# A change to a kernel

A Trainium2 kernel in raw Bass. Each change is traced through the code before it is run; then its result is given, and at the end why.

## The inputs

From the reference program:

~~~python
D_MODEL = 1024
BATCH = 1
SEQ = 512
DEPTH = 1
DEC_BATCH = 8
DEC_SEQ = 1
PAST_LEN = 256
PAGE_SIZE = 128
HEAD_DIM = 64
N_HEADS_A = 8
N_HEADS_B = 8
N_IDX_HEADS = 8
IDX_DIM = 64
TOPK_MAX = 256
D_FF = 4 * D_MODEL
Q_BLOCK = 128
FORGET_BIAS = 2.0
EPS = 1e-6
MASK_VALUE = -1e30
WIDTH_A = N_HEADS_A * HEAD_DIM
WIDTH_B = N_HEADS_B * HEAD_DIM
IN_SIZES = (WIDTH_A, WIDTH_A, WIDTH_A, WIDTH_B, WIDTH_B, WIDTH_B, N_IDX_HEADS * IDX_DIM, IDX_DIM, N_IDX_HEADS, N_HEADS_B, D_MODEL, D_MODEL)
D_IN = 3 * WIDTH_A + 3 * WIDTH_B + N_IDX_HEADS * IDX_DIM + IDX_DIM + N_IDX_HEADS + N_HEADS_B + 2 * D_MODEL
kernel_name = 'hybrid_dsa_fox_decode_step'
~~~

The reference program's inputs, by name, type and shape:

~~~text
x_prompt: float32 [1, 512, 1024]
x_sample: float32 [8, 1, 1024]
cache_k_a: float32 [1, 20, 128, 8, 64]
cache_v_a: float32 [1, 20, 128, 8, 64]
cache_k_idx: float32 [1, 20, 128, 64]
cache_k_b: float32 [1, 20, 128, 8, 64]
cache_v_b: float32 [1, 20, 128, 8, 64]
cache_logf_b: float32 [1, 20, 128, 8]
page_table: int32 [8, 2]
c_prompt: float32 [1, 1024]
c_sample: float32 [8, 1024]
w_ada: float32 [1, 1024, 6144]
b_ada: float32 [1, 6144]
g_norm1: float32 [1, 1024]
w_in: float32 [1, 1024, 5712]
b_forget: float32 [1, 8]
g_qa: float32 [1, 64]
g_ka: float32 [1, 64]
g_qb: float32 [1, 64]
g_kb: float32 [1, 64]
w_o_a: float32 [1, 512, 1024]
w_o_b: float32 [1, 512, 1024]
w_out: float32 [1, 1024, 1024]
g_norm2: float32 [1, 1024]
w_up: float32 [1, 1024, 4096]
w_down: float32 [1, 4096, 1024]
~~~

## The kernel

This version passes the check below. Parts that the changes do not touch are left out, as marked.

~~~python
from contextlib import ExitStack
import numpy as np
import concourse.bass as bass
from concourse import mybir
ALU = mybir.AluOpType
ACT = mybir.ActivationFunctionType
F32 = mybir.dt.float32
F32R = mybir.dt.float32r
I32 = mybir.dt.int32
AX_X = mybir.AxisListType.X
P = 128
DM = 1024
# ... lines 13 to 16 left out
H = 8
HD = 64
NCH = DM // P
QB = SEQ // P
PAGE = 128
NPAGE = 2
PAST = PAGE * NPAGE
L = PAST + 1
TOPK_P = 128
TOPK_S = L // 4
# ... lines 27 to 31 left out
SLOPES = [2.0 ** (-8.0 * (h + 1) / H) for h in range(H)]
QA, KA, VA, QBC, KBC, VBC, QI, KI, WI, FL, GA, GB = np.cumsum(
    [0, 512, 512, 512, 512, 512, 512, 512, 64, 8, 8, 1024]).tolist()
# ... lines 35 to 45 stand in the diff
T_WO = T_GATE + 2 * NCH
T_ADA = T_WO + NCH
T_OUT = T_ADA + 32 - N_ADA
T_MLP = T_OUT + NCH
RAW = 4
# ... lines 51 to 60 stand in the diff
    return p // 4, p % 4
def pair_tile(p, kd):
    return T_PAIR + [(q, kind, k) for q, _, kind, k in STREAM].index((p, "w", kd))
def ada_tile(i):
    if T_ADA <= i < T_OUT:
        return N_ADA + i - T_ADA
# ... lines 67 to 75 stand in the diff
    if i == T_SMALL:
        return 3
# ... lines 78 to 83 left out
def landed_value(i):
    return 16 * sum(dma_count(j) for j in range(i % RAW, i + 1, RAW))
def par(i):
    return 0 if i < T_GATE + 4 else i % 2
def act_evac_value(i, half):
    return 2 * i + half + 1
def layer(nc, a):
    ctx = ExitStack()
    with ctx:
# ... lines 93 to 96 left out
        def sb(name, shape, dt=F32, at=None):
            size = int(np.prod(shape[1:])) * 4
            size += -size % 32
            if at is None:
                at = place["at"]
# ... lines 102 to 108 left out
        cmask = new("cmask", [P, P])
# ... lines 110 to 138 left out
        tok = new("tok", [P, 2, SEQ])
# ... lines 140 to 142 left out
        v_tok = new("v_tok", [P, 2, QB, P])
# ... lines 144 to 146 left out
        fbc = new("fbc", [P, 2, 2, SEQ])
        fd_at = place["at"]
        fdiag = new("fdiag", [P, 2, SEQ])
# ... lines 150 to 176 left out
        dist_s, _, at = sb("dist_s", [NS, L], F32, dist_at)
        assert at <= lg_at
        gate, _, rows_at = sb("gate", [P, 2 * NCH, T], F32, base)
        kv1, _, at = sb("kv1", [P, NPAGE, SEQ], F32, lg_at)
        prod0, _, at = sb("prod0", [P, NPAGE, SEQ], F32, at)
        prod1, _, at = sb("prod1", [P, NPAGE, SEQ], F32, at)
        ptz, _, at = sb("ptz", [P, 2 * NPAGE, 9 * NS * H], F32, at)
        qbc1, _, at = sb("qbc1", [P, SEQ], F32, at)
        lgs, _, at = sb("lgs", [P, 2, NPAGE, NS * H], F32, at)
        assert at <= pt_at + 4 * 4096, (at, pt_at)
        rows_l, _, at = sb("rows_l", [64, 2, L], F32, rows_at)
        rows_f, _, at = sb("rows_f", [64, L], F32, at)
        pself, _, at = sb("pself", [64, 2, H], F32, at)
        qbc0, _, at = sb("qbc0", [P, SEQ], F32, at)
# ... lines 191 to 193 left out
        om, _, at = sb("om", [64, 2, SEQ], F32, kv0_at)
# ... lines 195 to 212 left out
        ada, _, e1 = sb("ada", [P, 2, NCH, SEQ], F32, o_at)
# ... lines 214 to 219 left out
        bank = [ctx.enter_context(nc.psum_tensor(f"bank{i}", [P, SEQ], F32)) for i in range(8)]
        negf_d = nc.dram_tensor("negf_d", (H, SEQ), F32).ap()
# ... lines 222 to 227 left out
        fbc_landed = [sem("fbc_landed0"), sem("fbc_landed1")]
# ... lines 229 to 252 left out
        act_evac = sem("act_evac")
# ... lines 254 to 259 left out
        tok_ready = sem("tok_ready")
        tok_read = sem("tok_read")
        v_ready = sem("v_ready")
# ... lines 263 to 265 left out
        lg_ready = sem("lg_ready")
# ... lines 267 to 270 left out
        pv_done = sem("pv_done")
# ... lines 272 to 274 left out
        idx_relu = sem("idx_relu")
        idx_sum = sem("idx_sum")
        sel_ready = sem("sel_ready")
        sm_ready = sem("sm_ready")
# ... lines 279 to 285 left out
        side_read = sem("side_read")
# ... lines 287 to 329 left out
        k_stored = sem("k_stored")
        v_stored = sem("v_stored")
# ... lines 332 to 334 left out
        def tile_dmas(i):
            dst = raw[:, i % RAW]
# ... lines 337 to 356 left out
            elif i < T_ADA:
                m = i - T_WO
                return [(dst[:, 0:4], wob_v[:, :, m * P:(m + 1) * P]), (dst[:, 4:8], woa_v[:, :, m * P:(m + 1) * P])]
            else:
                m = i - T_OUT
                return [(dst, wout_v[:, :, m * P:(m + 1) * P])]
            return [(dst, w_in_v[:, :, col:col + P])]
# ... lines 364 to 368 left out
        wup_v = a["w_up"][0].rearrange("(k p) n -> p k n", p=P)
        wdn_v = a["w_down"][0].rearrange("(k p) n -> p k n", p=P)
# ... lines 371 to 376 stand in the diff
            return 16 * (NPAGE + 1) * (n // 2 + 1)
        block = ctx.enter_context(nc.Block())
        @block.sync
        def _(sp):
            def small(dst, src):
                sp.dma_start(dst, src).then_inc(small_landed, 16)
# ... lines 383 to 390 left out
            small(gk_row[:, 0, :], a["g_kb"][0].partition_broadcast(P))
# ... lines 392 to 398 left out
            for b in range(2):
                sp.dma_start(ada[:, b], ada_v[:, :, b * SEQ:(b + 1) * SEQ]).then_inc(ada_landed[b], 16)
            for b in range(2, ADA_BLOCKS):
                sp.wait_ge(mod_done, b - 1)
                sp.dma_start(ada[:, b % 2], ada_v[:, :, b * SEQ:(b + 1) * SEQ]).then_inc(ada_landed[b % 2], 16)
            def load(i):
                if i == T_SMALL:
                    sp.wait_ge(zeroed, 1)
                if i >= RAW:
                    sp.wait_ge(lo_ready, i - RAW + 1)
                for dst, src in tile_dmas(i):
                    sp.dma_start(dst, src).then_inc(raw_landed[i % RAW], 16)
# ... lines 411 to 415 left out
            sp.dma_start(negf_d, lf[ROW_FL:ROW_FL + H, 1, 0:SEQ]).then_inc(negf_stored, 16)
# ... lines 417 to 431 left out
            def sample_stores(m):
                ts = [ts_b, ts_a][m]
                sp.wait_ge(ts_norm, 2 * m + 2)
                sp.wait_ge(side_read, [9, 13][m])
# ... lines 436 to 469 stand in the diff
                for pg in range(NPAGE):
                    sp.dma_start(dst[:, pg, :], a[which + "ba"[m]][0, bass.ds(pages[b * NPAGE + pg], 1)].rearrange("o p h d -> p (o h d)"))\
                        .then_inc(landed, 16)
            def load_keys(n):
# ... lines 474 to 476 left out
                sp.dma_start(qbc[n % 2][:, :], q_d[n // NS, n % NS].partition_broadcast(P)).then_inc(kv_landed[n % 2], 16)
            def load_values(v):
                if v < 2:
                    sp.wait_ge([prod_dve, prod_pool][v], NS)
                elif v < 4:
                    sp.wait_ge(prod_used, 2 * NS - 3 + v)
                else:
                    sp.wait_ge(pv_used, v - 3)
# ... lines 485 to 492 stand in the diff
                if i == T_GATE + 8:
                    sample_stores(1)
                    sp.wait_ge(q_stored, 32)
                    sp.wait_ge(o_lo_ready, N_PAIRS)
# ... lines 497 to 530 left out
            sp.wait_ge(k_stored, 16 * N_PAIRS)
            sp.wait_ge(v_stored, 16 * N_PAIRS)
        @block.gpsimd
        def _(pool):
            steps = [0]
            def link(ins):
                steps[0] += 1
                ins.then_inc(pool_self, 1)
                pool.wait_ge(pool_self, steps[0])
# ... lines 540 to 572 left out
            def power(n):
                pool.wait_ge(ms_tok, n + 1)
                if n >= 1:
                    pool.wait_ge(tok_read, n)
# ... lines 577 to 580 left out
            for p in range(N_PAIRS):
                if p == 0:
                    power(0)
                    for qb in range(1, QB):
# ... lines 585 to 592 left out
                    power(2 * p + 1)
                if p == 5:
# ... lines 595 to 600 stand in the diff
                sample_power(n)
            pool.wait_ge(o_lo_ready, N_PAIRS)
            pool.memset(ptz[:, :, :], 0.0).then_inc(s_consts, 1)
            for n in range(1, 2 * NS, 2):
# ... lines 605 to 607 left out
                pool.tensor_tensor(prod1[:, :, :], kv1[:, :, :], qbc1[:, :].unsqueeze(1).to_broadcast([P, NPAGE, SEQ]), ALU.mult)\
                    .then_inc(prod_pool, 1)
        @block.tensor
        def _(pe):
# ... lines 612 to 661 left out
            def project(i, half):
# ... lines 663 to 666 left out
                if ada_tile(i - 1) is not None:
                    pe.wait_ge(act_evac, 2 * i)
                    if half == 1:
                        pe.wait_ge(mod_ready, ADA_BLOCKS + (ada_tile(i - 1) + 1) // 2)
                elif i >= 1:
                    before = i - 1 if par(i - 1) == par(i) else i - 2
                    pe.wait_ge(act_evac, act_evac_value(before, half))
# ... lines 674 to 676 left out
            def ada_product(i, bk):
# ... lines 678 to 680 left out
                if n % 2 == 0 and i != T_ADA:
                    pe.wait_ge(act_evac, evacuated(i))
# ... lines 683 to 692 left out
            def ada_turn(i, bk):
                n = ada_tile(i) // 2
                pe.wait_ge(act_evac, evacuated(i + 1))
                pe.wait_ge(mod_ready, ADA_BLOCKS + n)
                for u in range(2):
                    last = tr(bk[:, 18 * u:18 * u + 18], mod_row2[:, n % 2, u * P:(u + 1) * P], ident[0:18, 0:18])
                last.then_inc(mod_turned, 1)
            def scores(U):
                p, hh, qb = U // 8, U // 4 % 2, U % 4
                if U >= 2:
                    pe.wait_ge(lg_ready, U - 1)
                if U % 8 == 0:
                    pe.wait_ge(back_read, 2 * p + 2)
                mm(bank[4 + U % 2][:, 0:width(qb)], q_pad[:, p % 2, hh, qb * P:(qb + 1) * P],
                   k_fm[:, p % 2, 0:width(qb)], start=True, stop=True).then_inc(s_done, 1)
            def turn_probs(U):
                qb = U % 4
                pe.wait_ge(p_ready, U + 1)
                if U >= 1:
                    pe.wait_ge(pt_ready, U)
                for kb in range(qb + 1):
                    last = tr(bank[6][:, kb * P:(kb + 1) * P], lg[:, U % 3, kb * P:(kb + 1) * P], ident[:, :])
                last.then_inc(pt_done, 1)
            def values(p, hh):
                pe.wait_ge(pt_ready, 8 * p + 4 * hh + 4)
                pe.wait_ge(v_ready, p + 1)
                if p >= 1:
                    pe.wait_ge(o_lo_ready, p)
                for kb in range(QB):
                    last = mm(bank[7][64 * hh:64 * hh + 64, kb * P:SEQ], v_tok[:, p % 2, kb, 64 * hh:64 * hh + 64],
                              p_t[:, hh, kb, kb * P:SEQ], start=kb == 0, stop=kb == QB - 1)
                last.then_inc(pv_done, 1)
            def to_tokens(p, kd):
                pe.wait_ge(act_evac, act_evac_value(pair_tile(p, kd), 1))
                if kd == 0:
                    if p == 0:
# ... lines 729 to 739 stand in the diff
            def to_features(p, kd):
                pe.wait_ge(tok_read if kd == 0 else tok_ready, 2 * p + 1 if kd == 0 else p + 1)
                if p == 0 and kd == 0:
                    pe.wait_ge(smt_ready, 1)
                if 2 * p + kd >= 1:
                    pe.wait_ge(back_read, 2 * p + kd)
                for t in range(QB):
                    last = tr(bank[3][:, t * P:(t + 1) * P], tok[:, kd, t * P:(t + 1) * P], ident[:, :])
                last.then_inc(back_done, 1)
            def index_scores(n):
                qb, h = 1 + n // H, n % H
                if n >= 2:
                    pe.wait_ge(idx_relu, n - 1)
                mm(bank[4 + n % 2][:, 0:width(qb)], q_idx[:, h, qb * P:(qb + 1) * P], ki2[:, 0:width(qb)],
                   start=True, stop=True).then_inc(idx_done, 1)
            def side_step(e):
# ... lines 756 to 764 stand in the diff
                        last = tr(bk[:, q * P:(q + 1) * P], ki_pg[:, 4 * e + q].rearrange("p a d -> p (a d)"), ident[:, :])
                elif e == 4:
                    pe.wait_ge(side_read, 4)
# ... lines 768 to 771 left out
                elif e == 5:
# ... lines 773 to 782 left out
            for i in range(T_PAIR):
                project(i, 0)
                project(i, 1)
                if i == 2:
                    pe.wait_ge(sm_ready, 3)
# ... lines 788 to 833 stand in the diff
            def turn_rows():
                pe.wait_ge(prod_used, 2 * NS)
                pe.wait_ge(side_read, len(SIDE))
# ... lines 837 to 866 left out
            pe.wait_ge(o_hi_ready, N_PAIRS)
            pe.wait_ge(o_lo_ready, N_PAIRS)
# ... lines 869 to 887 left out
            pe.wait_ge(act_evac, act_evac_value(T_WO - 1, 1))
# ... lines 889 to 947 left out
        def _(act):
            A = nc.scalar.activation
            steps = [0]
            def link(ins):
                steps[0] += 1
                ins.then_inc(act_self, 1)
                act.wait_ge(act_self, steps[0])
# ... lines 955 to 987 left out
            def round_w(i):
                act.wait_ge(raw_landed[i % RAW], landed_value(i))
                if i >= SPL:
                    act.wait_ge(proj_done, 2 * (i - SPL + 1))
                A(w_hi[:, i % SPL], raw[:, i % RAW], ACT.Copy).then_inc(hi_ready, 1)
            def keep_samples(i, b, chunk):
                A(z_s[:, chunk, :], bank[b][:, HALF - NS:HALF], ACT.Copy)
            def store_z(p, kd, half):
# ... lines 996 to 998 left out
                if half == 0:
                    if p >= 1:
                        act.wait_ge(tok_done, 3 * (p - 1) + kd + 1)
                    A(z[:, kd, 0:HALF], bank[0][:, 0:HALF], ACT.Copy).then_inc(act_evac, 1)
                else:
                    A(z[:, kd, HALF:SEQ], bank[1][:, 0:SEQ - HALF], ACT.Copy)
                    A(z_s[:, 12 * m + 4 * kd + c, :], bank[1][:, SEQ - HALF:HALF], ACT.Copy).then_inc(act_evac, 1)
            def store_gate(i, j, half):
                act.wait_ge(proj_done, 2 * i + half + 1)
                if j < 3:
                    act.wait_ge(k_stored, 16 * N_PAIRS)
                A(gate[:, j, half * HALF:(half + 1) * HALF], bank[half + 4 * par(i)][:, 0:HALF], ACT.Copy).then_inc(act_evac, 1)
            def exps(U):
                w = width(U % 4)
                act.wait_ge(lg_ready, U + 1)
                A(lg[:, U % 3, 0:w], lg[:, U % 3, 0:w], ACT.Exp, bias=stat[:, 8 + U % 8:9 + U % 8],
                  accum_out=stat[:, 16 + U % 8:17 + U % 8]).then_inc(e_ready, 1)
            def store_pt(U):
                p, hh, qb = U // 8, U // 4 % 2, U % 4
                act.wait_ge(pt_done, U + 1)
                if p >= 1:
                    act.wait_ge(pv_done, 2 * (p - 1) + hh + 1)
                A(p_t[:, hh, 0:qb + 1, qb * P:(qb + 1) * P], bank[6][:, 0:width(qb)].rearrange("p (k c) -> p k c", k=qb + 1),
                  ACT.Copy).then_inc(pt_ready, 1)
            def square_tok(p, kd):
                act.wait_ge(tok_done, 3 * p + kd + 1)
                if 2 * p + kd >= 1:
                    act.wait_ge(ms_tok, 2 * p + kd)
                A(sq[:, :], bank[2][:, :], ACT.Square).then_inc(tok_sq, 1)
            def store_back(p, kd):
                m = pair_mixer(p)[0]
# ... lines 1030 to 1037 left out
                else:
                    A(k_fm[:, p % 2, :], bank[3][:, :], ACT.Copy).then_inc(back_read, 1)
            def store_v(p):
# ... lines 1041 to 1046 stand in the diff
                A(o_hi[:, p, 0:SEQ], bank[7][:, :], ACT.Copy).then_inc(o_hi_ready, 1)
            def relu_scores(n):
                w = width(1 + n // H)
                act.wait_ge(idx_done, n + 1)
                if n >= 2:
                    act.wait_ge(idx_sum, n - 1)
                if n < 2:
                    act.wait_ge(smt_done, 1)
                A(rbuf[:, n % 2, 0:w], bank[4 + n % 2][:, 0:w], ACT.Relu).then_inc(idx_relu, 1)
            def ada_rows(i, bk):
                n = ada_tile(i) // 2
                act.wait_ge(proj_done, 2 * (i + 1))
                act.wait_ge(mod_turned, ADA_BLOCKS + n - 1)
                A(mod_row2[:, n % 2, :], bk[0:18, 0:2 * P], ACT.Copy).then_inc(act_evac, 4)
            def side_store(e):
# ... lines 1062 to 1071 left out
                ins.then_inc(side_read, 1)
            round_w(0)
            round_w(1)
            for i in range(T_PAIR):
                for half in range(2):
                    act.wait_ge(proj_done, 2 * i + half + 1)
                    lo, hi = half * HALF, min(half * HALF + HALF, SEQ)
                    if i == T_SMALL:
                        A(zsm[:, half * HALF:(half + 1) * HALF], bank[half][:, 0:HALF], ACT.Copy).then_inc(act_evac, 1)
# ... lines 1081 to 1088 left out
                    last.then_inc(act_evac, 1)
                round_w(i + 2)
                if i == 1:
                    act.wait_ge(sm_ready, 1)
                    rows = slice(ROW_FL, ROW_FL + H)
                    link(A(lf[rows, 2, :], lf[rows, 1, :], ACT.Exp, scale=-1.0))
                    A(lf[rows, 3, :], lf[rows, 2, :], ACT.Ln, bias=1.0).then_inc(lf_step, 1)
                if i == 3:
# ... lines 1097 to 1140 stand in the diff
                    A(rows_l[:, m, :], rows_l[:, m, :], ACT.Exp, bias=col64[:, 2 + m:3 + m],
                      accum_out=col64[:, 4 + m:5 + m]).then_inc(rows_e, 1)
# ... lines 1143 to 1148 left out
            for i in range(T_GATE + 3, T_WO):
# ... lines 1150 to 1153 left out
                for half in range(2):
                    store_gate(i, i - T_GATE, half)
                round_w(i + 2)
            for j in range(2 * NCH):
                if j == 0:
                    act.wait_ge(act_evac, act_evac_value(T_WO - 1, 1))
# ... lines 1160 to 1179 left out
            def round_loop(i, it):
                act.wait_ge(raw_landed[i % RAW], it * 16 + landed_value(i))
                act.wait_ge(proj_done, it * 8 + 2 * (i - SPL + 1))
                A(w_hi[:, i % SPL], raw[:, i % RAW], ACT.Copy).then_inc(hi_ready, 1)
            def up_tile(q, b, it):
                n = 32 * q + 2 * b
                for half in range(2):
# ... lines 1187 to 1189 left out
                    A(u_f[:, 2 * (b % 2) + half, :], bank[half + 4 * ((T_MLP + b) % 2)][:, 0:HALF], ACT.Relu).then_inc(act_evac, 1)
# ... lines 1191 to 1214 left out
            for j in range(0, NCH, 2):
                act.wait_ge(y_done, j + 1)
                A(y_tok[:, :, j * P:(j + 1) * P], bank[j % 4][:, :].rearrange("p (t c) -> p t c", t=QB), ACT.Copy).then_inc(y_act, 1)
# ... lines 1218 to 1221 left out
        def _(dve):
            steps = [0]
            def link(ins):
                steps[0] += 1
                ins.then_inc(dve_self, 1)
                dve.wait_ge(dve_self, steps[0])
# ... lines 1228 to 1253 left out
            def mod_pair(i, bk):
                n = ada_tile(i) // 2
                at = slice(4 * ADA_BLOCKS + 2 * n, 4 * ADA_BLOCKS + 2 * n + 2)
                turned = bk[:, 0:36].rearrange("p (u c) -> p u c", u=2)
                dve.wait_ge(mod_turned, ADA_BLOCKS + n + 1)
                link(dve.tensor_tensor(mod_t[:, at, :], turned[:, :, 0:9], vec_t[:, at].unsqueeze(2).to_broadcast([P, 2, 9]), ALU.add))
                dve.tensor_tensor(mod_t[:, at, :], mod_t[:, at, :], turned[:, :, 9:18], ALU.add).then_inc(mod_ready, 1)
# ... lines 1261 to 1286 left out
            def rest_w(i):
                dve.wait_ge(hi_ready, i + 1)
                dve.tensor_tensor(w_lo[:, i % SPL], raw[:, i % RAW], w_hi[:, i % SPL].bitcast(F32), ALU.subtract).then_inc(lo_ready, 1)
            def index_sum(n):
# ... lines 1291 to 1301 left out
            def top_round(r):
# ... lines 1303 to 1312 left out
            def logits(U):
                p, hh, qb = U // 8, U // 4 % 2, U % 4
# ... lines 1315 to 1336 left out
                dve.tensor_scalar(nm, mx, -1.0, None, ALU.mult).then_inc(lg_ready, 1)
            def probs(U):
                w = width(U % 4)
                dve.wait_ge(e_ready, U + 1)
                link(dve.reciprocal(stat[:, 25:26], stat[:, 16 + U % 8:17 + U % 8]))
                dve.tensor_scalar(lg[:, U % 3, 0:w], lg[:, U % 3, 0:w], stat[:, 25:26], None, ALU.mult).then_inc(p_ready, 1)
            def mean_squares(p, kd):
                dve.wait_ge(tok_sq, 2 * p + kd + 1)
                link(dve.tensor_reduce(ms8[:, :], sq[:, :].rearrange("p (g d) -> p g d", d=HD), AX_X, ALU.add))
                dve.tensor_scalar(ms8[:, :], ms8[:, :], 1.0 / HD, EPS, ALU.mult, ALU.add).then_inc(ms_tok, 1)
            def normalize(p, kd):
                m = pair_mixer(p)[0]
                dve.wait_ge(rstd_tok, 2 * p + kd + 1)
                if p >= 1:
                    dve.wait_ge(back_done, 2 * (p - 1) + kd + 1)
                    if kd == 1:
                        dve.wait_ge(k_stored, 16 * p)
                out = tok[:, kd, :].rearrange("p (g d) -> p g d", d=HD)
                dve.tensor_tensor(out, bank[2][:, :].rearrange("p (g d) -> p g d", d=HD),
                                  rs8[:, :].unsqueeze(2).to_broadcast([P, 8, HD]), ALU.mult).then_inc(tok_read, 1)
                if kd == 1:
                    dve.wait_ge(tok_read, 2 * p + 2)
                    dve.tensor_tensor(out, out, gk_row[:, m, :].unsqueeze(1).to_broadcast([P, 8, HD]), ALU.mult).then_inc(tok_ready, 1)
            def rest_o(p):
                dve.wait_ge(o_hi_ready, p + 1)
                dve.tensor_tensor(o_lo[:, p, 0:SEQ], bank[7][:, :], o_hi[:, p, 0:SEQ].bitcast(F32), ALU.subtract).then_inc(o_lo_ready, 1)
            def padded_queries():
# ... lines 1364 to 1369 left out
            def index_sum_s():
                dve.wait_ge(side_read, 5)
                dve.wait_ge(wbc_landed, 16)
                link(dve.tensor_tensor(isr[:, :, :, :], isr[:, :, :, :], wbc[:, :, :].unsqueeze(2).to_broadcast([P, NS, NPAGE, H]), ALU.mult))
                dve.tensor_reduce(iss[:, :, :], isr[:, :, :, :], AX_X, ALU.add).then_inc(is_sum, 1)
            def heads(row):
                return row.rearrange("p (g d) -> p g d", d=HD)
            def sample_square(n):
                row = [ts_b, ts_a][n // 2][:, n % 2, :]
                dve.wait_ge(side_read, [7, 8, 11, 12][n])
                if n == 0:
                    dve.wait_ge(lg_ready, 8 * 4)
                link(dve.tensor_tensor(sqs[:, :], row, row, ALU.mult))
                link(dve.tensor_reduce(s8[:, n, :], heads(sqs[:, :]), AX_X, ALU.add))
                dve.tensor_scalar(s8[:, n, :], s8[:, n, :], 1.0 / HD, EPS, ALU.mult, ALU.add).then_inc(ts_ms, 1)
            def sample_norm(n):
                m = n // 2
                dve.wait_ge(ts_rs, n + 1)
                view = heads([ts_b, ts_a][m][:, n % 2, :])
                gain = (gk_row[0:NS, m, :] if n % 2 else gq_row[:, m, :]).unsqueeze(1).to_broadcast([NS, H, HD])
                link(dve.tensor_tensor(view, view, s8[:, 4 + n, :].unsqueeze(2).to_broadcast([NS, H, HD]), ALU.mult))
                dve.tensor_tensor(view, view, gain, ALU.mult).then_inc(ts_norm, 1)
            def own_key(m):
                ts = [ts_b, ts_a][m]
                dve.wait_ge(ts_norm, 2 * m + 2)
                link(dve.tensor_tensor(sqs[:, :], ts[:, 0, :], ts[:, 1, :], ALU.mult))
                link(dve.tensor_reduce(s8[:, 9 + m, :], heads(sqs[:, :]), AX_X, ALU.add))
            def own_index():
                dve.wait_ge(side_read, 10)
                link(dve.tensor_tensor(heads(sqs[:, :]), heads(ts_b[:, 3, :]), sm_tok_s[:, 0:HD].unsqueeze(1).to_broadcast([NS, H, HD]), ALU.mult))
                link(dve.tensor_reduce(s8[:, 11, :], heads(sqs[:, :]), AX_X, ALU.add))
                link(dve.scalar_tensor_tensor(out=s8[:, 11, :], in0=s8[:, 11, :], scalar=0.0, in1=s8[:, 8, :],
                                              op0=ALU.max, op1=ALU.mult))
                link(dve.tensor_reduce(srow[:, PAST:L], s8[:, 11, :], AX_X, ALU.add))
            def top_s(rounds, last):
                for _ in range(rounds):
                    link(dve.max(out=m8[0:NS, :], in_=srow[:, :]))
                    link(dve.match_replace(out=srow[:, :], in_to_replace=m8[0:NS, :], in_values=srow[:, :], imm_value=TAKEN))
                if last:
                    dve.wait_ge(s_consts, 2)
                    link(dve.tensor_scalar(srow[:, :], srow[:, :], TAKEN, 1.0, ALU.is_equal, ALU.subtract))
# ... lines 1411 to 1422 stand in the diff
            rows = slice(ROW_FL, ROW_FL + H)
            rest_w(0)
            rest_w(1)
            dve.wait_ge(act_evac, 2)
            dve.tensor_copy(ki2[0:64, :], zsm[0:64, 0:SEQ])
            dve.tensor_copy(ki2[64:128, :], zsm[0:64, 0:SEQ])
            link(dve.tensor_scalar(lf[rows, 0, :], zsm[rows, :], bforget[rows, 0:1], None, ALU.add))
            link(dve.tensor_scalar(lf[rows, 1, :], lf[rows, 0, :], -1.0, None, ALU.mult))
            dve.tensor_tensor(lf[rows, 1, :], lf[rows, 1, :], lf[rows, 0, :], ALU.max).then_inc(sm_ready, 1)
            rest_w(2)
            rest_w(3)
            dve.wait_ge(lf_step, 1)
            dve.scalar_tensor_tensor(out=zsm[rows, :], in0=lf[rows, 0, :], scalar=0.0, in1=lf[rows, 3, :],
                                     op0=ALU.min, op1=ALU.subtract).then_inc(sm_ready, 2)
            dve.wait_ge(sm_ready, 3)
            link(dve.tensor_scalar(lf[rows, 0, :], zsm[rows, :], -1.0, None, ALU.mult))
            dve.tensor_tensor_scan(lf[rows, 1, 0:SEQ], ones[rows, 0:1].to_broadcast([H, SEQ]), lf[rows, 0, 0:SEQ], 0.0,
                                   ALU.mult, ALU.add).then_inc(negf_ready, 1)
            rest_w(4)
            dve.wait_ge(smt_ready, 1)
            dve.tensor_scalar(wi_tok[:, :, :], abias[:, :].rearrange("p (t c) -> p t c", t=QB)[:, :, 64:64 + H],
                              H ** -0.5, QK_SCALE, ALU.mult, ALU.mult).then_inc(sm_ready, 1)
# ... lines 1445 to 1487 stand in the diff
                    dve.wait_ge(kv_landed[0], kv_value(n))
                    if n >= 2:
                        dve.wait_ge(prod_used, n - 1)
                    dve.tensor_tensor(prod0[:, :, :], kv0[:, :, :], qbc0[:, :].unsqueeze(1).to_broadcast([P, NPAGE, SEQ]), ALU.mult)\
                        .then_inc(prod_dve, 1)
                dve.wait_ge([prod_dve, prod_pool][n % 2], n // 2 + 1)
                dve.tensor_reduce(lgs[:, m, :, H * b:H * b + H], prod[n % 2][:, :, :].rearrange("p g (h d) -> p g h d", d=HD), AX_X, ALU.add)\
                    .then_inc(prod_used, 1)
            def rows_logits():
                dve.wait_ge(rows_turned, 1)
                own = bank[7][0:64, 0:24]
                for j in range(3):
                    link(dve.tensor_tensor_reduce(pself[:, 0, :], own[:, 8 * j:8 * j + 8], pick[:, :], 1.0, 0.0, ALU.mult, ALU.add,
# ... lines 1501 to 1553 left out
            for i in range(T_WO, T_ADA):
# ... lines 1555 to 1557 left out
                for half in range(2):
# ... lines 1559 to 1564 left out
                    dve.tensor_tensor(mix[:, half, 2, :], mix[:, half, 0, :], mix[:, half, 1, :], ALU.add).then_inc(mf_ready, 1)
# ... lines 1566 to 1569 left out
            def add_gated(bk, half, m, vec, done):
# ... lines 1571 to 1576 left out
                last = dve.scalar_tensor_tensor(out=xs, in0=bk[:, 0:n].unsqueeze(1), scalar=g[:, 0, 0:1], in1=xs,
                                                op0=ALU.mult, op1=ALU.add)
                if half:
                    dve.wait_ge(xs_ready, done + 1)
                    last = dve.tensor_tensor(x_t[:, m, SEQ:T], x_t[:, m, SEQ:T], xs8[:, 0:1, :], ALU.add)
# ... lines 1582 to 1649 left out
~~~

## The check

Each version is built for the chip and then run in the instruction-level simulator with its race detector on. The run must end, and the outputs must be finite and agree with the reference within bounds. A version can fail by a data race, a semaphore race, a deadlock, NaN or inf, wrong values, a read of memory that it has not written, or a refusal by the build. The simulator fills memory that was never written with NaN and refuses most reads of bytes that still belong to an earlier tile.

## Change 1, to the kernel above

~~~diff
--- before.py
+++ after.py
@@ -35,11 +35,12 @@
 N_PAIRS = 8
 T_SMALL, T_QI = 0, 1
 T_PAIR = T_QI + 4
-HALVES_AT = [[0, 1, 2, 3, 4, 5] if p == 0 else [0, 1, 2, 4, 6, 7] if p < 5 else [0, 1, 2, 3, 6, 7] for p in range(N_PAIRS + 1)]
-ADA_AT = [[] if p < 5 else [4, 5, 8, 9, 10, 11] for p in range(N_PAIRS + 1)]
+SLOTS = 8
+HALVES_AT = [0, 1, 2, 3, 6, 7]
+ADA_AT = [[4, 5] if p > 0 else [] for p in range(N_PAIRS + 1)]
 STREAM = []
 for _p in range(N_PAIRS + 1):
-    _items = [(HALVES_AT[_p][2 * kd + 1], "w", kd) for kd in range(3)] + [(s, "ada", 0) for s in ADA_AT[_p]]
+    _items = [(HALVES_AT[2 * kd + 1], "w", kd) for kd in range(3)] + [(s, "ada", 0) for s in ADA_AT[_p]]
     STREAM += [(_p, s, kind, kd) for s, kind, kd in sorted(_items)]
 N_ADA = sum(kind == "ada" for _, _, kind, _ in STREAM)
 T_GATE = T_PAIR + len(STREAM) - 3
@@ -51,10 +52,10 @@
 SPL = 2
 ADA_BLOCKS = 4
 ROW_FL = 96
-SIDE = [(2, 9), (2, 10), (2, 11), (3, 9),
-        (3, 11), (4, 9),
-        (4, 10), (4, 11), (5, 9), (5, 11),
-        (8, 0), (8, 1), (8, 2)]
+SIDE = [(1, 6), (1, 7), (2, 6), (2, 7),
+        (3, 6), (4, 7),
+        (5, 6), (5, 7), (6, 6), (6, 7),
+        (8, 1), (8, 2), (8, 3)]
 KEYS_AT = [2, 2, 3, 2, 3, 2, 2]
 VALUES_AT = {13: 6, 14: 6, 15: 4}
 def pair_mixer(p):
@@ -67,9 +68,10 @@
     if 0 <= i - T_PAIR < len(STREAM) and STREAM[i - T_PAIR][2] == "ada":
         return sum(item[2] == "ada" for item in STREAM[:i - T_PAIR])
     return None
+def slot_before(p, s):
+    return (p, s - 1) if s else (p - 1, SLOTS - 1)
 def split_at(p, s):
-    before = (p, s - 1) if s else (p - 1, 11)
-    return [T_PAIR + n + SPL for n, item in enumerate(STREAM) if item[:2] == before]
+    return [T_PAIR + n + SPL for n, item in enumerate(STREAM) if item[:2] == slot_before(p, s)]
 def loads_at(p, s):
     return ([T_PAIR + 1 + RAW] if (p, s) == (0, 0) else []) + [i + RAW for i in split_at(p, s)]
 def dma_count(i):
@@ -371,6 +373,9 @@
         sel_at = [0, 0, 256, 640]
         def width(qb):
             return (qb + 1) * P
+        ITERATIONS = [(p, s) for p in range(N_PAIRS + 1) for s in range(SLOTS)] + [(N_PAIRS + 1, s) for s in range(4)]
+        N_UNITS = N_PAIRS * 2 * QB
+        K_BACK = 6
         ADA_TILE_AT = {(p, s): T_PAIR + n for n, (p, s, kind, _) in enumerate(STREAM) if kind == "ada"}
         ADA_SECOND = {at: i for at, i in ADA_TILE_AT.items() if ada_tile(i) % 2}
         def kv_value(n):
@@ -436,34 +441,32 @@
                 sp.dma_start(q_d[m], ts[:, 0, :]).then_inc(q_stored, 16)
                 for j, name in ((1, ["k_b_s", "k_a_s"][m]), (2, ["v_b_s", "v_a_s"][m])):
                     sp.dma_start(a[name][0, :, 0].rearrange("b h d -> b (h d)"), ts[:, j, :]).then_inc(stored, 16)
-            for p in range(N_PAIRS + 1):
-                m, c = pair_mixer(p)
-                for s in range(12):
-                    if s == 0 and m == 0:
-                        if p >= 2:
-                            sp.wait_ge(lg_ready, 8 * (p - 1))
-                        for hh in range(2):
-                            sp.dma_start(fbc[:, p % 2, hh, :], negf_d[2 * c + hh].partition_broadcast(P)).then_inc(fbc_landed[p % 2], 16)
-                    for i in loads_at(p, s):
-                        load(i)
-                    if p == N_PAIRS:
-                        continue
-                    if s == HALVES_AT[p][3] + 3:
-                        sp.wait_ge(tok_ready, p + 1)
-                        dst = a[["k_b_p", "k_a_p"][m]][0, 0].rearrange("(t p) h d -> p t (h d)", p=P)
-                        sp.dma_start(dst[:, :, c * P:(c + 1) * P], tok[:, 1, :].rearrange("p (t c) -> p t c", t=QB)).then_inc(k_stored, 16)
-                    if s == HALVES_AT[p][5] + 2:
-                        sp.wait_ge(v_ready, p + 1)
-                        dst = a[["v_b_p", "v_a_p"][m]][0, 0].rearrange("(t p) h d -> p t (h d)", p=P)
-                        sp.dma_start(dst[:, :, c * P:(c + 1) * P], v_tok[:, p % 2]).then_inc(v_stored, 16)
-                if p == 1:
+            for p, s in ITERATIONS:
+                if s == 0 and p < 4:
+                    if p >= 2:
+                        sp.wait_ge(lg_ready, 8 * (p - 1))
+                    for hh in range(2):
+                        sp.dma_start(fbc[:, p % 2, hh, :], negf_d[2 * p + hh].partition_broadcast(P)).then_inc(fbc_landed[p % 2], 16)
+                for i in loads_at(p, s):
+                    load(i)
+                if s == K_BACK and p < N_PAIRS:
+                    m, c = pair_mixer(p)
+                    sp.wait_ge(tok_ready, p + 1)
+                    dst = a[["k_b_p", "k_a_p"][m]][0, 0].rearrange("(t p) h d -> p t (h d)", p=P)
+                    sp.dma_start(dst[:, :, c * P:(c + 1) * P], tok[:, 1, :].rearrange("p (t c) -> p t c", t=QB)).then_inc(k_stored, 16)
+                if s == 1 and 1 <= p <= N_PAIRS:
+                    m, c = pair_mixer(p - 1)
+                    sp.wait_ge(v_ready, p)
+                    dst = a[["v_b_p", "v_a_p"][m]][0, 0].rearrange("(t p) h d -> p t (h d)", p=P)
+                    sp.dma_start(dst[:, :, c * P:(c + 1) * P], v_tok[:, (p - 1) % 2]).then_inc(v_stored, 16)
+                if (p, s) == (1, 7):
                     sp.wait_ge(wi_ready, 1)
                     sp.dma_start(wi_d, s8[:, 8, :]).then_inc(wi_stored, 16)
-                if p == 2:
+                if (p, s) == (2, 7):
                     sp.wait_ge(wi_stored, 16)
                     sp.dma_start(wbc[:, :, :], wi_d.rearrange("b h -> (b h)").partition_broadcast(P).rearrange("p (b h) -> p b h", h=H))\
                         .then_inc(wbc_landed, 16)
-                if p == 6:
+                if (p, s) == (7, 7):
                     sample_stores(0)
             def load_pages(dst, which, unit, landed):
                 m, b = unit // NS, unit % NS
@@ -485,8 +488,6 @@
                 load_pages(vbuf[v % 4], "cache_v_", v, val_landed[v % 4])
             keys_at = [(T_GATE + 8 + j, count) for j, count in enumerate(KEYS_AT)]
             values_at = [(T_GATE + 5 + j, count) for j, count in VALUES_AT.items()]
-            for i in loads_at(N_PAIRS + 1, 0):
-                load(i)
             for i in range(T_GATE + 8, T_MLP):
                 if i >= T_GATE + 9:
                     load(i)
@@ -595,6 +596,7 @@
                     pool.wait_ge(lg_ready, 8 * 4)
                     pool.iota(dist_s[:, :], pattern=[[1, L]], base=-PAST, channel_multiplier=0, allow_small_or_imprecise_dtypes=True)\
                         .then_inc(s_consts, 1)
+                if p == 6:
                     for n in range(2):
                         sample_power(n)
             for n in range(2, 4):
@@ -729,11 +731,11 @@
                         pe.wait_ge(smt_ready, 1)
                     else:
                         pe.wait_ge(v_ready, p)
-                        before = sum(at[0] < p for at in SIDE)
-                        if before:
-                            pe.wait_ge(side_read, before)
                 else:
                     pe.wait_ge(tok_read, 2 * p + kd)
+                before = sum(at[0] < p or (kd == 2 and at[0] == p) for at in SIDE)
+                if before:
+                    pe.wait_ge(side_read, before)
                 for t in range(QB):
                     last = tr(bank[2][:, t * P:(t + 1) * P], z[:, kd, t * P:(t + 1) * P], ident[:, :])
                 last.then_inc(tok_done, 1)
@@ -756,9 +758,12 @@
                 p, bk = SIDE[e][0], bank[2 + e % 2]
                 if e >= 2:
                     pe.wait_ge(side_read, e - 1)
-                if p < N_PAIRS:
-                    pe.wait_ge(v_ready, p + 1)
+                if p == N_PAIRS:
+                    pe.wait_ge(v_ready, p)
+                elif e % 2:
                     pe.wait_ge(back_read, 2 * p + 2)
+                else:
+                    pe.wait_ge(tok_read, 2 * p + 2)
                 if e < 4:
                     pe.wait_ge(kip_landed, 16 * 2 * NS * NPAGE)
                     for q in range(4):
@@ -788,46 +793,42 @@
                     for t in range(QB):
                         tr(bank[2][:, t * P:(t + 1) * P], zsm[:, t * P:(t + 1) * P], ident[:, :])
                     tr(bank[3][0:NS, 0:P], zsm[:, SEQ:T], ident[:, :]).then_inc(smt_done, 1)
-            for p in range(N_PAIRS + 1):
-                for s in range(12):
-                    before = (p, s - 1) if s else (p - 1, 11)
-                    if before in ADA_SECOND:
-                        ada_turn(ADA_SECOND[before], bank[1])
-                    if s in HALVES_AT[p]:
-                        half = HALVES_AT[p].index(s)
-                        project(pair_tile(p, half // 2), half % 2)
-                    if (p, s) in ADA_TILE_AT:
-                        ada_product(ADA_TILE_AT[p, s], bank[0])
-                    if p == 0:
-                        if s == 0:
-                            pe.wait_ge(act_evac, act_evac_value(T_PAIR - 1, 1))
-                            pe.wait_ge(sm_ready, 3)
-                        index_scores(2 * s)
-                        index_scores(2 * s + 1)
-                    else:
-                        if 2 <= s < 10:
-                            turn_probs(8 * (p - 1) + s - 2)
-                        if s < 8:
-                            if p == 1 and s < 2:
-                                pe.wait_ge(idx_relu, 24)
-                            scores(8 * (p - 1) + s)
-                        if s == 6:
-                            values(p - 1, 0)
-                        if s == 10:
-                            values(p - 1, 1)
-                    if p < N_PAIRS:
-                        if s == HALVES_AT[p][1] + 1:
-                            to_tokens(p, 0)
-                        if s == HALVES_AT[p][3] + 1:
-                            to_tokens(p, 1)
-                            to_features(p, 0)
-                        if s == HALVES_AT[p][5] + 1:
-                            to_tokens(p, 2)
-                            to_features(p, 1)
-                    if (p, s) in SIDE:
-                        side_step(SIDE.index((p, s)))
-            if (N_PAIRS, 11) in ADA_SECOND:
-                ada_turn(ADA_SECOND[N_PAIRS, 11], bank[1])
+            for p, s in ITERATIONS:
+                U = SLOTS * (p - 1) + s
+                if slot_before(p, s) in ADA_SECOND:
+                    ada_turn(ADA_SECOND[slot_before(p, s)], bank[1])
+                if s in HALVES_AT and p <= N_PAIRS:
+                    project(pair_tile(p, HALVES_AT.index(s) // 2), HALVES_AT.index(s) % 2)
+                if p == 0:
+                    if s == 0:
+                        pe.wait_ge(act_evac, act_evac_value(T_PAIR - 1, 1))
+                        pe.wait_ge(sm_ready, 3)
+                    for n in range(3 * s, 3 * s + 3):
+                        index_scores(n)
+                if 0 <= U - 2 < N_UNITS:
+                    turn_probs(U - 2)
+                if 0 <= U < N_UNITS:
+                    if U < 2:
+                        pe.wait_ge(idx_relu, 24)
+                    scores(U)
+                if s == 6 and 1 <= p <= N_PAIRS:
+                    values(p - 1, 0)
+                if s == 2 and p >= 2:
+                    values(p - 2, 1)
+                if p < N_PAIRS:
+                    if s == 2:
+                        to_tokens(p, 0)
+                    if s == 4:
+                        to_tokens(p, 1)
+                        to_features(p, 0)
+                    if s == K_BACK:
+                        to_features(p, 1)
+                if s == 0 and 1 <= p <= N_PAIRS:
+                    to_tokens(p - 1, 2)
+                if (p, s) in ADA_TILE_AT:
+                    ada_product(ADA_TILE_AT[p, s], bank[0])
+                if (p, s) in SIDE:
+                    side_step(SIDE.index((p, s)))
             def spread_dist():
                 pe.wait_ge(dist_ready, 1)
                 mm(bank[6][0:64, 0:L], spread[:, :], srow[:, :], start=True, stop=True).then_inc(dist_spread, 1)
@@ -1041,6 +1042,7 @@
                 act.wait_ge(tok_done, 3 * p + 3)
                 if p >= 2:
                     act.wait_ge(v_stored, 16 * (p - 1))
+                    act.wait_ge(pv_done, 2 * (p - 1))
                 A(v_tok[:, p % 2], bank[2][:, :].rearrange("p (t c) -> p t c", t=QB), ACT.Copy).then_inc(v_ready, 1)
             def round_o(p):
                 act.wait_ge(pv_done, 2 * p + 2)
@@ -1097,44 +1099,40 @@
                     act.wait_ge(smt_done, 1)
                     A(abias[:, :], bank[2][:, :], ACT.Copy)
                     A(sm_tok_s[:, :], bank[3][0:NS, 0:P], ACT.Copy).then_inc(smt_ready, 1)
-            for p in range(N_PAIRS + 1):
-                for s in range(12):
-                    before = (p, s - 1) if s else (p - 1, 11)
-                    if before in ADA_SECOND:
-                        ada_rows(ADA_SECOND[before], bank[0])
-                    for i in split_at(p, s):
-                        round_w(i)
-                    if s in HALVES_AT[p]:
-                        kd, half = divmod(HALVES_AT[p].index(s), 2)
-                        if p < N_PAIRS:
-                            store_z(p, kd, half)
-                        else:
-                            store_gate(pair_tile(p, kd), kd, half)
-                    if p == 0:
-                        relu_scores(2 * s)
-                        relu_scores(2 * s + 1)
+            for p, s in ITERATIONS:
+                U = SLOTS * (p - 1) + s
+                before = slot_before(p, s)
+                if before in ADA_SECOND:
+                    ada_rows(ADA_SECOND[before], bank[0])
+                for i in split_at(p, s):
+                    round_w(i)
+                if s in HALVES_AT and p <= N_PAIRS:
+                    kd, half = divmod(HALVES_AT.index(s), 2)
+                    if p < N_PAIRS:
+                        store_z(p, kd, half)
                     else:
-                        if s < 8:
-                            exps(8 * (p - 1) + s)
-                        if 2 <= s < 10:
-                            store_pt(8 * (p - 1) + s - 2)
-                        if s == 10:
-                            round_o(p - 1)
-                    if p < N_PAIRS:
-                        if s == HALVES_AT[p][1] + 1:
-                            square_tok(p, 0)
-                        if s == HALVES_AT[p][3] + 1:
-                            square_tok(p, 1)
-                            store_back(p, 0)
-                        if s == HALVES_AT[p][5] + 1:
-                            store_back(p, 1)
-                            store_v(p)
-                    if before in SIDE:
-                        side_store(SIDE.index(before))
-            if (N_PAIRS, 11) in ADA_SECOND:
-                ada_rows(ADA_SECOND[N_PAIRS, 11], bank[0])
-            for i in split_at(N_PAIRS + 1, 0):
-                round_w(i)
+                        store_gate(pair_tile(p, kd), kd, half)
+                if p == 0:
+                    for n in range(3 * s, 3 * s + 3):
+                        relu_scores(n)
+                if 0 <= U < N_UNITS:
+                    exps(U)
+                if 0 <= U - 2 < N_UNITS:
+                    store_pt(U - 2)
+                if s == 2 and p >= 2:
+                    round_o(p - 2)
+                if p < N_PAIRS:
+                    if s == 2:
+                        square_tok(p, 0)
+                    if s == 4:
+                        square_tok(p, 1)
+                        store_back(p, 0)
+                    if s == K_BACK:
+                        store_back(p, 1)
+                if s == 0 and 1 <= p <= N_PAIRS:
+                    store_v(p - 1)
+                if before in SIDE:
+                    side_store(SIDE.index(before))
             def row_exps():
                 for m in range(2):
                     act.wait_ge(rows_lg, m + 1)
@@ -1411,12 +1409,12 @@
                     dve.scalar_tensor_tensor(out=srow[:, :], in0=srow[:, :], scalar=-MASK, in1=dist_s[:, :],
                                              op0=ALU.mult, op1=ALU.add).then_inc(dist_ready, 1)
             SAMPLE_STEPS = {
-                (1, 8): padded_queries,
-                (4, 1): index_sum_s,
-                (5, 8): lambda: sample_square(0), (5, 9): lambda: sample_norm(0),
-                (5, 10): lambda: sample_square(1), (5, 11): lambda: sample_norm(1),
-                (6, 8): lambda: own_key(0), (6, 10): own_index,
-                (7, 8): lambda: top_s(TOPK_S // 16, False), (7, 10): lambda: top_s(TOPK_S // 16, True),
+                (1, 6): padded_queries,
+                (4, 0): index_sum_s,
+                (6, 5): lambda: sample_square(0), (6, 6): lambda: sample_norm(0),
+                (6, 7): lambda: sample_square(1), (7, 0): lambda: sample_norm(1),
+                (7, 1): lambda: own_key(0), (7, 2): own_index,
+                (7, 3): lambda: top_s(TOPK_S // 16, False), (7, 5): lambda: top_s(TOPK_S // 16, True),
                 (8, 3): lambda: sample_square(2), (8, 4): lambda: sample_norm(2),
                 (8, 5): lambda: sample_square(3), (8, 6): lambda: sample_norm(3), (8, 7): lambda: own_key(1),
             }
@@ -1445,43 +1443,39 @@
             dve.wait_ge(sm_ready, 4)
             rest_w(5)
             rest_w(6)
-            for p in range(N_PAIRS + 1):
-                for s in range(12):
-                    before = (p, s - 1) if s else (p - 1, 11)
-                    if before in ADA_SECOND:
-                        mod_pair(ADA_SECOND[before], bank[1])
-                    if p == 0:
-                        index_sum(2 * s)
-                        index_sum(2 * s + 1)
-                    else:
-                        if p <= 4 and s == 0:
-                            dve.wait_ge(fbc_landed[(p - 1) % 2], 32 * ((p - 1) // 2 + 1))
-                            for hh in range(2):
-                                link(dve.tensor_tensor(fdiag[:, hh, :].rearrange("p (t c) -> p t c", t=QB),
-                                                       fbc[:, (p - 1) % 2, hh, :].rearrange("p (t c) -> p t c", t=QB),
-                                                       cmask[:, :].unsqueeze(1).to_broadcast([P, QB, P]), ALU.add))
-                        if 1 <= s < 9:
-                            probs(8 * (p - 1) + s - 1)
-                        if s < 8:
-                            logits(8 * (p - 1) + s)
-                        if s == 11:
-                            rest_o(p - 1)
-                    for i in split_at(p, s):
-                        rest_w(i)
-                    if p < N_PAIRS:
-                        for kd in range(2):
-                            if s == HALVES_AT[p][2 * kd + 1] + 1:
-                                mean_squares(p, kd)
-                            if s == HALVES_AT[p][2 * kd + 1] + 2:
-                                normalize(p, kd)
-                    if 1 <= p <= 4:
-                        top_round(12 * (p - 1) + s)
-                    if (p, s) in SAMPLE_STEPS:
-                        SAMPLE_STEPS[p, s]()
-            if (N_PAIRS, 11) in ADA_SECOND:
-                mod_pair(ADA_SECOND[N_PAIRS, 11], bank[1])
-            for i in split_at(N_PAIRS + 1, 0):
-                rest_w(i)
+            rounds = 0
+            for p, s in ITERATIONS:
+                U = SLOTS * (p - 1) + s
+                before = slot_before(p, s)
+                if before in ADA_SECOND:
+                    mod_pair(ADA_SECOND[before], bank[1])
+                if p == 0:
+                    for n in range(3 * s, 3 * s + 3):
+                        index_sum(n)
+                if 1 <= p <= 4 and s == 0:
+                    dve.wait_ge(fbc_landed[(p - 1) % 2], 32 * ((p - 1) // 2 + 1))
+                    for hh in range(2):
+                        link(dve.tensor_tensor(fdiag[:, hh, :].rearrange("p (t c) -> p t c", t=QB),
+                                               fbc[:, (p - 1) % 2, hh, :].rearrange("p (t c) -> p t c", t=QB),
+                                               cmask[:, :].unsqueeze(1).to_broadcast([P, QB, P]), ALU.add))
+                if 0 <= U - 1 < N_UNITS:
+                    probs(U - 1)
+                if 0 <= U < N_UNITS:
+                    logits(U)
+                if s == 3 and p >= 2:
+                    rest_o(p - 2)
+                for i in split_at(p, s):
+                    rest_w(i)
+                if p < N_PAIRS:
+                    if s in (2, 4):
+                        mean_squares(p, s // 2 - 1)
+                    if s in (3, 5):
+                        normalize(p, s // 2 - 1)
+                while 0 <= U and rounds < min(48, (U + 1) * 48 // 32):
+                    top_round(rounds)
+                    rounds += 1
+                if (p, s) in SAMPLE_STEPS:
+                    SAMPLE_STEPS[p, s]()
             def sample_keys(n):
                 m, b = n // NS, n % NS
                 if n % 2 == 0:
~~~

### Trace

1. Hunks in order.
- Constants: 8 slots per pair, `HALVES_AT = [0,1,2,3,6,7]`, ada tiles at slots 4, 5 for p ≥ 1. `N_ADA` goes from 4×6 = 24 to 8×2 = 16, so `T_OUT - T_ADA` grows from 8 to 16.
- `SIDE`: new (p, s) positions on banks 2 and 3.
- `slot_before`, `ITERATIONS` (9×8 + 4 trips), `K_BACK = 6`.
- SP loop: `fbc` loads, K store at s = 6, V store at s = 1 of the next pair, `sample_stores(0)` at (7,7).
- Pool: `sample_power(0..1)` moves to p == 6.
- `to_tokens`: `side_read` wait for every kd (bank 2).
- `side_step`: new waits on `v_ready`, `back_read`, `tok_read`.
- PE, ACT, DVE loops flattened; `store_v` gains `pv_done`; `SAMPLE_STEPS` moved.

2. Tile numbering. `len(STREAM)` = 27 + 16 = 43, `T_GATE` = 45. Order per pair: w0 (slot 1), w1 (3), ada (4), ada (5), w2 (7). `ada_rows` adds 4 to `act_evac` per ada pair, so the two-per-tile count holds. Tail tiles number `16 + i - T_ADA`, starting even. `split_at(9, 0)` is now inside `ITERATIONS`, which replaces the removed trailing loops.

3. Banks 0 and 1 around ada. At s = 6 PE runs `ada_turn(i, bank[1])`, waiting `act_evac ≥ evacuated(i+1)`; ACT issues `ada_rows` first at s = 6, needing `proj_done` from `ada_product` at s = 5. Then `project(w2, 0)` waits `act_evac ≥ 2*i`; half 1 at s = 7 waits `mod_ready`, which `mod_pair` raises at DVE s = 6. For w0 at s = 0 the wait is on the halves of the previous w2, evacuated at s = 6, 7. No cycle appears. `ada_product` lines 678 to 692 are partly left out.

4. Bank 2, regular users. Sequence for pair p: s0 `to_tokens(p-1, 2)` waits `tok_read ≥ 2p`; s2 `to_tokens(p, 0)` waits `v_ready ≥ p`; s4 `to_tokens(p, 1)` waits `tok_read ≥ 2p+1`. Each matches the prior reader (`normalize`, `store_v`, `normalize`). `square_tok` precedes `normalize` through `ms_tok` and `rstd_tok`.

5. Bank 2, side steps. Even e: 0 (1,6), 2 (2,6), 4 (3,6), 6 (5,6), 8 (6,6), 10 (8,1), 12 (8,3). Each with p < 8 waits `tok_read ≥ 2p+2`, raised by `normalize(p, 1)` at s = 5. The next writer, `to_tokens(p, 2)`, counts sides with `at[0] <= p`: p = 1 gives 2, p = 2 gives 4, p = 7 gives 10. `side_store` for (1,7) is issued on ACT at the end of (2,0), while `to_tokens(1, 2)` is on PE at (2,0).

6. Is that a cycle? ACT at (2,0) in order: `round_w`, `store_z(2,0,0)`, `exps(8)`, `store_pt(6)`, then `store_v(1)` with `act.wait_ge(tok_done, 3 * p + 3)` = 6, and only afterwards `if before in SIDE: side_store(...)` with before = (1,7), e = 1.
PE at (2,0): `to_tokens(1, 2)` computes `before = sum(at[0] < p or (kd == 2 and at[0] == p) ...)` with p = 1, kd = 2. Both (1,6) and (1,7) count, so `pe.wait_ge(side_read, 2)`.

7. Values at that point. `side_read` rises only in `side_store` (`ins.then_inc(side_read, 1)`, called from the ACT loop). e = 0 is stored at ACT (1,7), giving 1. e = 1 is stored at the end of ACT (2,0), behind the wait in `store_v(1)`.
`tok_done` increments in PE order: `to_tokens(0,0)` 1, (0,1) 2, (0,2) at (1,0) 3, (1,0) at (1,2) 4, (1,1) at (1,4) 5, and (1,2) at (2,0) is the sixth. It comes from the last transpose, which sits after the `side_read ≥ 2` wait.
So PE needs `side_read` = 2 before raising `tok_done` to 6; ACT needs `tok_done` = 6 before issuing the store that raises `side_read` to 2. The Trainium skill, PSUM page, states that the ScalarE queue is strict FIFO, so `side_store(1)` cannot pass the wait. Lines 1062 to 1071 of `side_store` are left out; the other waits (5 for `index_sum_s`, 13 in total for 13 steps) agree with one increment per step. The cycle is closed on every schedule.

8. Why the old code escaped. There the wait stood only under kd == 0, at slot 2, and counted `at[0] < p`; a side at slot 11 was stored at the next slot 0, with no wait on that pair's `tok_done` ahead of it. The new kd == 2 term pulls a slot-7 side into a slot-0 wait.

9. Is something met earlier, in p = 0, 1 or the start of 2?
- `to_tokens(0, 2)` at (1,0): `before` = 0, no wait. It waits on `act_evac` for `store_z(0,2,1)` from (0,7). `store_v(0)` follows at ACT (1,0).
- Index scores: n = 3s..3s+2 cover 0..23; ACT and DVE use the same ranges, and `scores(0)`, `scores(1)` wait `idx_relu ≥ 24` before writing banks 4, 5.
- `z[:, 2]`: `store_z(1,2,0)` at (1,6) waits `tok_done ≥ 3`, reached at (1,0).
- `z[:, 0]`: `store_z(1,0,0)` at (1,0) waits 1, long met.
- `k_fm`, `q_pad`: `scores(0)` at (1,0) waits `back_read ≥ 2`, from `store_back(0,1)` at (0,6). `store_back(1, ·)` writes parity 1 while parity 0 is read.
- Bank 3: `side_step(1)` at (1,7) waits `back_read ≥ 4`, from `store_back(1,1)` at (1,6); ordered.
- `fdiag` at (2,0) is rewritten on DVE after `logits(7)`; that body is partly left out.
- K store at SP (0,6) waits `tok_ready ≥ 1` from (0,5); `normalize(1,1)` waits `k_stored ≥ 16`.
- `padded_queries` at DVE (1,6) and `side_step(0)` with `kip_landed` rest on lines left out.
None of the printed lines shows an unordered pair before (2,0).

10. Later places, briefly. The same pattern would recur at (3,0) with (2,7), and after (4,7), (5,7), (6,7). `values(p-1, 0)` at s = 6 waits `o_lo_ready ≥ p-1`, raised by `rest_o(p-2)` at s = 3. `store_v(p)` waits `pv_done ≥ 2(p-1)`, which needs `values(p-2, 1)` from (p,2), earlier than (p+1,0). The `top_round` count still reaches 48 at U = 31. None of this is reached.

11. Weighing. The cycle of steps 6 and 7 depends only on program order on PE and ACT and on printed counts, so it is certain. A race ahead of it could only lie in lines left out, and none is shown. The forecast is a stop at trip (2,0): PE waiting for `side_read ≥ 2` with the value at 1, ACT waiting for `tok_done ≥ 6` with the value at 5.

Verdict before the run: it deadlocks (chance of passing: 2 in 100).

### Result

The version deadlocked.

~~~text
DeadlockException: Deadlock detected!
simulate(): machine quiescent with 54 timeline(s) still parked — deadlock:
  core 0 I-1237: parked on SemWait { wait: SyncWait { sync_type: semaphore, id: 139, ant_name: Some("ms_tok"), wait_mode: sem_ge_imm, wait_value: Some(5), wait_reg: None }, receive_overhead_ns: 8 }
  core 0 I-2256: parked on SemWait { wait: SyncWait { sync_type: semaphore, id: 167, ant_name: Some("side_read"), wait_mode: sem_ge_imm, wait_value: Some(2), wait_reg: None }, receive_overhead_ns: 29 }
~~~

## Trying a fix

Steps 6 and 7 found it: the message's `side_read` wait for 2 is `to_tokens(1, 2)`, while `side_store(1)` stands behind `store_v(1)`. The `ms_tok` wait for 5 is Pool's downstream `power(4)`. Only the even slot-6 side uses bank 2, so the kd 2 count needs no slot-7 side.

~~~diff
--- before.py
+++ after.py
@@ -734,5 +734,5 @@
                 else:
                     pe.wait_ge(tok_read, 2 * p + kd)
-                before = sum(at[0] < p or (kd == 2 and at[0] == p) for at in SIDE)
+                before = sum(at[0] < p or (kd == 2 and at == (p, 6)) for at in SIDE)
                 if before:
                     pe.wait_ge(side_read, before)
~~~

For p = 1 the count becomes 1, raised on ACT at (1,7), before `store_v(1)`; pairs 2 to 6 follow the same order. Bank 3 stays guarded, because `to_tokens(p + 1, 0)` still waits for the slot-7 side before `to_features(p + 1, 0)`. The main risk is a fault hidden behind the deadlock: the later V work of pair 7 now runs beside `store_gate`, and the waits and overlays in left-out lines cannot be checked. Chance of passing: 66 in 100.

The patched version passed the check.

The run confirms that the narrowed count cures the deadlock. Bank 2 stays guarded, and no overlap or part of the change is given up; the patched version was not run on a chip. "Only the even slot-6 side uses bank 2" is false over all of `SIDE`: (8,1) and (8,3) use it too. Both come after `to_tokens(7, 2)` on PE, so the narrowed count needs neither. The call `power(4)` stands in left-out lines, but the wait for 5 fits `pool.wait_ge(ms_tok, n + 1)`.

## Why change 1 failed

The rule comes from the code: `act.wait_ge` holds every ACT instruction written after it, so two engines must not each wait for an increment issued behind the other's wait.

In the original kernel the `side_read` wait of `to_tokens` stood only under `kd == 0` at slot 2, so `to_tokens(p, 2)`, which feeds `store_v`, had no such wait of its own.

A chip would hang too (not run): the Trainium skill, "Debugging Trainium Hangs", names unsatisfiable semaphore waits as a cause of hangs.

The trace in hindsight. Steps 6 and 7 decided it, with the real cause; their counts (2 against 1, 6 against 5) hold.

Step 8 slips: "no wait on that pair's `tok_done` ahead of it". For the old side (2,11), stored at (3,0), `store_z(3, 0, 0)` waits for `tok_done` ≥ 7 first. It was harmless because `to_tokens(2, 0)` had raised 7 at (2,2). Step 1 also calls the `v_ready` and `back_read` waits of `side_step` new. Both stood there before: the change moves `v_ready` to pair 8 with a count of `p`, and keeps `back_read` for odd `e` below pair 8 only.

Steps 3, 7 and 9 rested partly on left-out lines (`ada_product`, `side_store`, `logits`, `padded_queries`). The first run reached the deadlock with no race reported, and the patched version passes, which closes those doubts in the simulator only. The recurrences in step 10 are the same fault, removed by the same narrowed count.

To carry over. When a schedule is re-slotted or a wait is widened to more calls, find the instruction that supplies each waited count, then list the waits ahead of it in its own engine's program order, those of earlier trips included. None of them may need, directly or through the waits of other engines, an increment that comes after the waiting instruction.
